# Transformer blocks: two attention mixers, convolutional FFN, gated delta rule and MLP

A Trainium2 kernel in Tile, and a series of changes to it. Each change is traced through the code, then its result is given.

The kernel keeps 512 tokens of 1024 features in one SBUF tile `x` of four 128-token blocks, which `deltanet` spills to DRAM and reloads, and runs an even mixer, an odd mixer, a convolutional FFN, a delta-rule mixer and an MLP over them. Dense products go through `mm3`, which takes each operand as a high and a low part and adds three TensorE matmuls in PSUM; weights stream through `wtile`. In `deltanet`, `_dn_qk` builds each head's matrices, `_dn_solve` inverts 32 by 32 triangular blocks, `_dn_post` joins them into 64-token chunks, and the generator `_dn_scan` carries the state over eight chunks, one per `next` after the first, for four heads at a time. PSUM is divided into the tags a to d with two slots each. Semaphores and slot hand-overs are generated from the tiles that each instruction reads and writes, so a tile whose slot is taken waits until every access to the previous owner has ended.

## The inputs

The reference program's inputs, by name, type and shape:

~~~text
x: float32 [1, 512, 1024]
norm_mix_pre: float32 [2, 1024]
norm_mix_post: float32 [2, 1024]
norm_ffn_pre: float32 [2, 1024]
norm_ffn_post: float32 [2, 1024]
even_w_in: float32 [1, 1024, 2216]
even_b_forget: float32 [1, 8]
even_q_norm: float32 [1, 384]
even_w_uq: float32 [1, 384, 768]
even_kv_norm: float32 [1, 256]
even_w_ukv: float32 [1, 256, 1024]
even_w_out: float32 [1, 1024, 1024]
odd_w_in: float32 [1, 1024, 3072]
odd_lambda_q1: float32 [1, 64]
odd_lambda_k1: float32 [1, 64]
odd_lambda_q2: float32 [1, 64]
odd_lambda_k2: float32 [1, 64]
odd_subln: float32 [1, 128]
odd_w_out: float32 [1, 1024, 1024]
ffn_w_up: float32 [2, 1024, 5632]
ffn_conv_w: float32 [2, 3, 2816]
ffn_conv_b: float32 [2, 2816]
ffn_w_down: float32 [2, 2816, 1024]
norm_mix_2: float32 [1, 1024]
norm_mlp_2: float32 [1, 1024]
norm_final_2: float32 [1024]
dn_w_in_2: float32 [1, 1024, 4112]
dn_conv_w_2: float32 [1, 4, 3072]
dn_a_log_2: float32 [1, 8]
dn_dt_bias_2: float32 [1, 8]
dn_norm_w_2: float32 [1, 128]
dn_w_out_2: float32 [1, 1024, 1024]
swa_w_qkv_2: float32 [0, 1024, 1280]
swa_b_qkv_2: float32 [0, 1280]
swa_sinks_2: float32 [0, 16]
swa_w_out_2: float32 [0, 1024, 1024]
swa_b_out_2: float32 [0, 1024]
rel_bias_2: float32 [32, 16]
mlp_w_up_2: float32 [1, 1024, 4096]
mlp_w_down_2: float32 [1, 4096, 1024]
~~~

## The kernel

This version passes the check below. Parts that the changes do not touch are left out, as marked.

~~~python
import math
from contextlib import ExitStack, contextmanager
import numpy as np
import concourse.bass as bass
import concourse.tile as tile
from concourse import mybir
F32 = mybir.dt.float32
F32R = mybir.dt.float32r
BF16 = mybir.dt.bfloat16
U8 = mybir.dt.uint8
AF = mybir.ActivationFunctionType
ALU = mybir.AluOpType
AX = mybir.AxisListType
PSUM = bass.MemoryType.PSUM
S = 512
D = 1024
P = 128
NT = S // P
KC = D // P
EPS = 1e-6
NEG = -1e30
DFF = 2816
NFF = DFF // P
DFF2 = 4096
LAMBDA_INIT = 0.8 - 0.6 * math.exp(-0.3 * 1)
class Kern:
    def __init__(self, nc, tc, a, ctx):
        self.nc, self.tc, self.a = nc, tc, a
        pool = lambda name, **kw: ctx.enter_context(tc.tile_pool(name=name, bufs=1, **kw))
        self.const = pool("const")
        self.hp = pool("hp")
        self.wp = pool("wp")
        self.small = pool("small")
        self.psum = pool("psum", space=PSUM)
        self.ident = self.const.tile([P, P], F32, name="ident")
        nc.sync.dma_start(self.ident, a["cst_ident"])
        self.eps = self.const.tile([P, 1], F32, name="eps")
        nc.vector.memset(self.eps, EPS)
        self.one = self.const.tile([P, 1], F32, name="one")
        nc.vector.memset(self.one, 1.0)
        self.dram = pool("dram", space=bass.MemoryType.DRAM)
        self.open_x()
        ctx.callback(self.close_x)
        self.lnexp()
        self.hT = None
    def open_x(self):
        self.xp = self.tc.alloc_tile_pool(name="xp", bufs=1, side="right", reuse_waits="tile")
        self.sp = self.xp
        self.x = self.xp.tile([P, NT, D], F32, name="x")
    def close_x(self):
        self.xp.release()
    def spill_x(self):
        self.xd = self.dram.tile([P, NT * D], F32, name="xd")
        self.nc.sync.dma_start(self.xd, self.x.rearrange("p t d -> p (t d)"))
        self.close_x()
    def reload_x(self):
        self.open_x()
        for t in range(NT):
            self.nc.sync.dma_start(self.x[:, t, :], self.xd[:, t * D:(t + 1) * D])
    def pool(self, name, **kw):
        return self.tc.tile_pool(name=name, bufs=1, reuse_waits="tile", **kw)
    def ps(self, tag, name="ps"):
        return self.psum.tile([P, 512], F32, tag=tag, name=name, bufs=2)
    def scr(self, name="scr"):
        return self.sp.tile([P, D], F32, tag="scr", name=name, bufs=2)
    @contextmanager
    def smalls(self, pool):
        kept, self.small = self.small, pool
        yield pool
        self.small = kept
    def sm(self, shape, name, bufs=2):
        return self.small.tile(shape, F32, tag=name, name=name, bufs=bufs)
    def gain(self, row, n=D):
        g = self.sp.tile([P, D], F32, tag="gain", name="gain", bufs=2)
        self.nc.scalar.dma_start(g[:, :n], row.partition_broadcast(P))
        return g
    def split(self, hi, lo, src):
        self.nc.scalar.copy(hi, src)
        self.nc.vector.tensor_tensor(lo, src, hi.bitcast(F32), ALU.subtract)
    def wtile(self, src, n=1024):
        raw = self.wp.tile([P, 1024], F32, tag="raw", name="raw", bufs=2)
        hi = self.wp.tile([P, 1024], F32R, tag="whi", name="whi", bufs=4)
        lo = self.wp.tile([P, 1024], F32R, tag="wlo", name="wlo", bufs=4)
        self.nc.sync.dma_start(raw[:, :n], src)
        self.split(hi[:, :n], lo[:, :n], raw[:, :n])
        return hi, lo
    def mm3(self, out, lhs, rhs, start, stop):
        mm = self.nc.tensor.matmul
        mm(out, lhs[0], rhs[0], start=start, stop=False)
        mm(out, lhs[0], rhs[1], start=False, stop=False)
        return mm(out, lhs[1], rhs[0], start=False, stop=stop)
    def lnexp(self):
        self.tc.keep_in_program_order(self.nc.scalar.preload_act_table_set("natural_log_exp_and_others"))
    def rstd(self, ss, n, name="rstd"):
        return self.rsqrt_ln(ss, n, int(ss.shape[1]), name)
    def new_hT(self):
        hi = self.hp.tile([P, KC, S], F32R, tag="hhi", name="hhi")
        lo = self.hp.tile([P, KC, S], F32R, tag="hlo", name="hlo")
        self.hT = (hi, lo)
    def prenorm(self, t, gain):
        nc = self.nc
        hi, lo = self.hT
        scr = self.scr("nrm")
        ss = self.sm([P, 1], "pn_ss")
        nc.scalar.activation(scr, self.x[:, t, :], AF.Square, accum_out=ss)
        r = self.rstd(ss, D, "pn_r")
        nc.vector.scalar_tensor_tensor(scr, self.x[:, t, :], r, gain, ALU.mult, ALU.mult)
        for half in range(2):
            pt = self.ps("ac"[half] if t < 2 else "bd"[half], "pn_t")
# ... lines 110 to 116 left out
    def postnorm_add(self, t, ps, gain):
        nc = self.nc
        scr = self.scr("post")
        ss = self.sm([P, 2], "po_ss")
        for h in range(2):
            nc.scalar.activation(scr[:, h * 512:(h + 1) * 512], ps[h], AF.Square, accum_out=ss[:, h:h + 1])
        st = self.sm([P, 1], "po_st")
        nc.vector.tensor_tensor(st, ss[:, 0:1], ss[:, 1:2], ALU.add)
        r = self.rstd(st, D, "po_r")
        for h in range(2):
            c = slice(h * 512, (h + 1) * 512)
            nc.vector.scalar_tensor_tensor(scr[:, c], ps[h], r, gain[:, c], ALU.mult, ALU.mult)
            nc.vector.tensor_tensor(self.x[:, t, c], self.x[:, t, c], scr[:, c], ALU.add)
    def plain_add(self, t, ps):
        for h in range(2):
            c = slice(h * 512, (h + 1) * 512)
            self.nc.vector.tensor_tensor(self.x[:, t, c], ps[h], self.x[:, t, c], ALU.add)
    def proj_A(self, ps, w, M, nk, rhs, cols=slice(0, S), woff=0):
        whi, wlo = w
        for k in range(nk):
            sl = slice(woff + k * M, woff + (k + 1) * M)
            self.mm3(ps[:M, cols], (whi[:, sl], wlo[:, sl]), (rhs[0][:, k, cols], rhs[1][:, k, cols]),
                     k == 0, k == nk - 1)
    def proj_A_group(self, ws, M, nk, rhs, pss):
        for half in range(2):
            for w, ps in zip(ws, pss):
                self.proj_A(ps, w, M, nk, rhs, slice(half * 256, half * 256 + 256))
    def proj_B(self, ps, t, ws, kper, N, lhs, nk=KC):
        tok = slice(t * P, (t + 1) * P)
        for k in range(nk):
            whi, wlo = ws[k // kper]
            sl = slice((k % kper) * N, (k % kper + 1) * N)
            self.mm3(ps[:, :N], (lhs[0][:, k, tok], lhs[1][:, k, tok]), (whi[:, sl], wlo[:, sl]),
                     k == 0, k == nk - 1)
    def proj_out(self, act, nk, wsrc, finish, tail=3, after=None):
        ps = [[self.ps(tags[t // 2], "o") for t in range(NT)] for tags in ("ab", "cd")]
        first = []
        def mms(k, t, h, w):
            hi, lo = act(k)
            tok = slice(t * P, (t + 1) * P)
            c = slice(h * 512, (h + 1) * 512)
            return self.mm3(ps[h][t], (hi[:, tok], lo[:, tok]), (w[0][:, c], w[1][:, c]), k == 0, k == nk - 1)
# ... lines 159 to 176 left out
    def transpose_P(self, PT, Pt, qb, name):
        nc = self.nc
        n = qb + 1
        pt = self.ps("b", name)
        for kb in range(n):
            nc.tensor.transpose(pt[:, kb * P:(kb + 1) * P], Pt[:, kb * P:(kb + 1) * P], self.ident)
        dst = PT[:, 0:n, qb * P:(qb + 1) * P]
        src = pt[:, :n * P].rearrange("p (k q) -> p k q", k=n)
        if qb % 2 == 0:
            nc.scalar.copy(dst, src)
        else:
            nc.vector.tensor_copy(dst, src)
    def softmax_head(self, pp, qT, kT, PT):
        nc = self.nc
        for qb in range(NT):
# ... lines 192 to 197 left out
            Pt = pp.tile([P, S], F32, tag="P", name="P", bufs=3)
            den = self.sm([P, 1], "den")
            nc.scalar.activation(Pt[:, :n], ps[:, :n], AF.Exp, bias=nmax, accum_out=den)
            rden = self.sm([P, 1], "rden")
            nc.vector.reciprocal(rden, den)
            nc.vector.tensor_scalar(Pt[:, :n], Pt[:, :n], rden, None, ALU.mult)
            self.transpose_P(PT, Pt, qb, "ptr")
    def pv_pair(self, po, j, v, vcol, PT):
        for kb in range(NT):
            self.nc.tensor.matmul(po[64 * j:64 * j + 64, kb * P:], v[:, kb, vcol:vcol + 64], PT[:, kb, kb * P:],
                                  start=kb == 0, stop=kb == NT - 1)
    def even_mixer(self, gain_post, after_block):
        nc, a = self.nc, self.a
        with self.pool("ev_o") as op_:
            oT = op_.tile([P, 8, S], F32, name="oT")
            with self.pool("ev") as pp, self.smalls(pp):
                self._even_attention(pp, oT)
            with self.pool("ev_w") as wo:
                ohi = wo.tile([P, 8, S], F32R, name="ohi")
                olo = wo.tile([P, 8, S], F32R, name="olo")
                for c in range(8):
                    self.split(ohi[:, c, :], olo[:, c, :], oT[:, c, :])
                def fin(t, ps):
                    self.postnorm_add(t, ps, gain_post)
                    after_block(t)
                self.proj_out(lambda k: (ohi[:, k, :], olo[:, k, :]), 8, lambda k: a["ev_wout"][k], fin)
    def _even_attention(self, pp, oT):
        nc, a = self.nc, self.a
        hT = self.hT
        mm = nc.tensor.matmul
        tab = pp.tile([P, S], F32, name="rope")
        nc.scalar.dma_start(tab, a["cst_rope"])
        rows = pp.tile([P, S], F32, name="rows")
        cpos, cneg, lf, krope = rows[0:8, :], rows[32:40, :], rows[64:72, :], rows[96:128, :]
        mask = pp.tile([P, P], F32, name="mask")
        nc.scalar.dma_start(mask, a["cst_mask"])
        self.maskb = pp.tile([P, P], BF16, name="maskb")
        nc.vector.tensor_copy(self.maskb, mask)
        self.identb = pp.tile([P, P], BF16, name="identb")
        nc.vector.tensor_copy(self.identb, self.ident)
        bf = pp.tile([P, 1], F32, name="bf")
        nc.scalar.dma_start(bf[64:72, :], a["ev_bf"])
        ws = [self.wtile(a["ev_wv"][i]) for i in range(4)]
        fv = pp.tile([P, NT, 512], F32, tag="v", name="fv", bufs=2)
# ... lines 242 to 252 left out
        G = slice(64, 72)
# ... lines 254 to 262 left out
        lft = pp.tile([P, NT * 8], F32, name="lft")
# ... lines 264 to 271 left out
        def qk_tiles():
            q = pp.tile([P, 2, S], F32, tag="q2", name="q2", bufs=2)
            k = pp.tile([P, 2, S], F32, tag="k2", name="k2", bufs=2)
            return q, k
        def attend(i, q, k, K, v, chunk):
            po = self.ps("d", "pv")
            PTs = []
            for j in range(2):
                PT = pp.tile([P, NT, S], F32, tag="PT", name="PT", bufs=2)
                self.softmax_head(pp, q[:K, j, :], k[:K, j, :], PT)
                PTs.append(PT)
            for j in range(2):
                self.pv_pair(po, j, v, (2 * i + j) * 64, PTs[j])
            nc.vector.tensor_copy(oT[:, chunk, :], po)
# ... lines 286 to 300 left out
        cT = (pp.tile([P, 5, S], F32R, name="chi"), pp.tile([P, 5, S], F32R, name="clo"))
        for c0, n, name, nw in ((0, 3, "ev_wcq", 4), (3, 2, "ev_wckv", 2)):
            W = n * P
# ... lines 304 to 320 left out
        mv = pp.tile([P, NT, 512], F32, tag="v", name="mv", bufs=2)
# ... lines 322 to 326 left out
        for i in range(4):
# ... lines 328 to 334 left out
            for j in range(2):
                pq = self.ps("c", "uq")
                self.proj_A(pq, w, P, 3, cq, woff=384 * j)
                nc.scalar.mul(q[0:64, j, :], pq[0:64, :], scale)
                tt = self.scr("rt")
                nc.vector.tensor_tensor(tt[64:96, 0:S], pq[64:96, :], tab[64:96, :], ALU.mult)
                nc.vector.tensor_tensor(tt[64:96, S:2 * S], pq[96:128, :], tab[96:128, :], ALU.mult)
                nc.gpsimd.tensor_tensor(q[64:96, j, :], tt[64:96, 0:S], tt[64:96, S:2 * S], ALU.add)
            attend(i, q, k, 96, mv, 4 + i)
    def odd_mixer(self, gain_post, after_block):
        nc, a = self.nc, self.a
        with self.pool("od_o") as op_:
            ohi = op_.tile([P, 8, S], F32R, name="ohi")
            olo = op_.tile([P, 8, S], F32R, name="olo")
            with self.pool("od") as pp, self.smalls(pp):
                self._odd_attention(pp, ohi, olo)
            def fin(t, ps):
                self.postnorm_add(t, ps, gain_post)
                after_block(t)
            self.proj_out(lambda k: (ohi[:, k, :], olo[:, k, :]), 8, lambda k: a["od_wout"][k], fin)
    def _odd_attention(self, pp, ohi, olo):
        nc, a = self.nc, self.a
        hT = self.hT
        mm = nc.tensor.matmul
        base = pp.tile([P, S], F32, name="abase")
        nc.scalar.dma_start(base, a["cst_dist"])
        lv = pp.tile([P, 4, 64], F32, name="lv")
        nc.scalar.dma_start(lv, a["od_lam"].partition_broadcast(P))
        sub = pp.tile([P, 1], F32, name="sub")
# ... lines 364 to 366 left out
        lp = pp.tile([P, 2, 64], F32, name="lp")
# ... lines 368 to 373 left out
        v = pp.tile([P, NT, D], F32, name="v")
# ... lines 375 to 380 left out
        for h in range(8):
            q = pp.tile([P, S], F32, tag="q", name="q", bufs=2)
            k = pp.tile([P, S], F32, tag="k", name="k", bufs=2)
# ... lines 384 to 389 left out
            bias = pp.tile([P, S], F32, tag="bias", name="bias", bufs=2)
            nc.gpsimd.tensor_scalar(bias, base, -(2.0 ** -(h + 1)), None, ALU.mult)
            PT = pp.tile([P, NT, S], F32, tag="PT", name="PT", bufs=2)
            r1s = self.sm([P, NT], "r1s", 2)
            for qb in range(NT):
# ... lines 395 to 397 left out
                for m in range(2):
# ... lines 399 to 401 left out
                    L = pp.tile([P, S], F32, tag=f"L{m}", name=f"L{m}", bufs=2)
# ... lines 403 to 420 left out
            o = pp.tile([P, NT, P], F32, tag="o", name="o", bufs=2)
            sq = pp.tile([P, NT, P], F32, tag="osq", name="osq", bufs=1)
# ... lines 423 to 433 left out
            nc.vector.scalar_tensor_tensor(olo[:, h, :], pt, sub, ohi.bitcast(F32)[:, h, :], ALU.mult, ALU.subtract)
    def rsqrt_ln(self, ss, n, w, name="rl"):
        nc = self.nc
        u = self.sm([P, w], name + "u", 2)
        y = self.sm([P, w], name + "y", 2)
        t = self.sm([P, w], name + "t", 2)
        nc.vector.tensor_scalar(u, ss, 1.0 / n, EPS, ALU.mult, ALU.add)
        nc.scalar.activation(y, u, AF.Ln)
        nc.scalar.activation(y, y, AF.Exp, scale=-0.5)
        nc.vector.tensor_tensor(t, y, y, ALU.mult)
        nc.vector.scalar_tensor_tensor(t, t, -0.5, u, ALU.mult, ALU.mult)
        nc.vector.scalar_tensor_tensor(y, t, 1.5, y, ALU.add, ALU.mult)
        return y
    def conv_ffn(self, l, gain_post, after_block):
        nc, a = self.nc, self.a
        with self.pool(f"ff{l}") as pp:
            cw = pp.tile([P, NFF, 4], F32, name="cw")
            nc.scalar.dma_start(cw, a["ff_conv"][l])
            ahi = pp.tile([P, NFF, S], F32R, name="ahi")
            alo = pp.tile([P, NFF, S], F32R, name="alo")
            for j in range(NFF):
                pg, pv = self.ps("a", "gate"), self.ps("b", "val")
                ws = [self.wtile(a["ff_wup"][l, 2 * j]), self.wtile(a["ff_wup"][l, 2 * j + 1])]
                if j == 0:
                    self.proj_A_group(ws, P, KC, self.hT, (pg, pv))
                else:
                    self.proj_A(pg, ws[0], P, KC, self.hT)
                    self.proj_A(pv, ws[1], P, KC, self.hT)
                c = pp.tile([P, S], F32, tag="cv", name="cv", bufs=2)
                nc.scalar.activation(c, pg, AF.Identity, bias=cw[:, j, 3:4], scale=cw[:, j, 2:3])
                for sft in (1, 2):
                    nc.vector.scalar_tensor_tensor(c[:, sft:], pg[:, :S - sft], cw[:, j, 2 - sft:3 - sft], c[:, sft:],
                                                   ALU.mult, ALU.add)
                nc.scalar.activation(c, c, AF.Gelu_apprx_tanh)
                if j == NFF - 1:
                    self.lnexp()
                nc.vector.tensor_tensor(c, c, pv, ALU.mult)
                self.split(ahi[:, j, :], alo[:, j, :], c)
            def fin(t, ps):
                self.postnorm_add(t, ps, gain_post)
                after_block(t)
            self.proj_out(lambda k: (ahi[:, k, :], alo[:, k, :]), NFF, lambda k: a["ff_wdown"][l, k], fin)
    def deltanet(self, after_block):
        nc, a = self.nc, self.a
        self.spill_x()
        with self.pool("dn_o") as op_:
            u = op_.tile([P, NT, 8, P], F32, name="u")
            rq = op_.tile([P, NT, 8], F32, name="rq")
            with self.pool("dn_t") as tp, self.pool("dn") as pp, self.smalls(pp):
                st = self._dn_gates(tp, pp)
                st.update(u=u, rq=rq)
                hd = [dict(h=h) for h in range(8)]
                for d in hd[:4]:
                    self._dn_qk(tp, pp, st, d)
                self._dn_solve(tp, st, hd[:4])
                for d in hd[:4]:
                    self._dn_v(tp, pp, st, d)
                for i in range(4):
                    self._dn_qk(tp, pp, st, hd[4 + i])
                    self._dn_post(tp, pp, st, hd[i])
                scan = self._dn_scan(pp, st, hd[:4], 0)
                next(scan)
                self._dn_solve(tp, st, hd[4:])
                for d in hd[4:]:
                    self._dn_v(tp, pp, st, d)
                    next(scan)
                    next(scan)
                ws = [self.wtile(a["dn_wz"][i]) for i in range(4)]
                for t in range(NT):
                    self._dn_post(tp, pp, st, hd[4 + t])
                    self._dn_gate(tp, st, t, 0, ws)
                scan = self._dn_scan(pp, st, hd[4:], 1)
                next(scan)
                ws = [self.wtile(a["dn_wz"][4 + i]) for i in range(4)]
                for t in range(NT):
                    next(scan)
                    next(scan)
                    self._dn_gate(tp, st, t, 1, ws)
            self.reload_x()
            self._dn_finish(u, after_block)
    def _dn_gates(self, tp, pp):
        nc, a = self.nc, self.a
        mm = nc.tensor.matmul
        st = {}
        t64 = tp.tile([P, 4, P], F32, tag="dm", name="t64")
        nc.scalar.dma_start(t64, a["cst_t64"])
        st["mask"] = pp.tile([P, P], F32, name="dmask")
        nc.scalar.dma_start(st["mask"], a["cst_dmask"])
        lev = tp.tile([P, P], F32, tag="junk", name="levf")
        nc.scalar.dma_start(lev, a["cst_lev"])
        st["lev"] = pp.tile([P, P], U8, name="lev")
# ... lines 525 to 527 left out
        st["sel"] = pp.tile([40, 8], F32R, name="sel")
        nc.scalar.copy(st["sel"], seln)
        st["cw"] = pp.tile([P, 24, 4], F32, name="dcw")
        nc.scalar.dma_start(st["cw"], a["dn_conv"])
        gv = pp.tile([P, 2, 8], F32, name="gv")
        nc.scalar.dma_start(gv, a["dn_gv"].partition_broadcast(P))
        ps = self.ps("c", "ba")
        self.proj_A(ps, self.wtile(a["dn_wba"], 8 * 40), 40, KC, self.hT)
        ba = tp.tile([P, S], F32, tag="qkv", name="ba", bufs=4)
        nc.scalar.copy(ba[0:40, :], ps[0:40, :])
        pt = self.ps("b", "bat")
        for t in range(NT):
            nc.tensor.transpose(pt[:, t * 40:t * 40 + 40], ba[0:40, t * P:(t + 1) * P], self.ident[0:40, 0:40])
        pt3 = pt[:, 0:160].rearrange("p (t c) -> p t c", t=NT)
        W = NT * 8
        def sm(name):
            return pp.tile([P, NT, 8], F32, name=name)
        pieces = tp.tile([P, 16, NT, 8], F32, tag="qkv", name="pieces", bufs=4)
        taken = []
        def tmp(name):
            taken.append(name)
            return pieces[:, len(taken) - 1, :, :]
        def soft(y, sign, out):
            e = tmp("sp_e%d" % (sign > 0))
            nc.vector.scalar_tensor_tensor(e, y, -1.0, y, ALU.mult, ALU.max)
            nc.scalar.activation(e, e, AF.Exp, scale=-1.0)
            nc.scalar.activation(e, e, AF.Ln, bias=self.one)
            nc.vector.tensor_scalar(out, y, sign, 0.0, ALU.mult, ALU.max)
            nc.vector.tensor_tensor(out, out, e, ALU.add)
        yb, ya, sp = tmp("yb"), tmp("ya"), tmp("sp")
        nlb = sm("nlb")
        nc.vector.tensor_copy(yb, pt3[:, :, 0:8])
        soft(yb, -1.0, nlb)
        nc.vector.tensor_tensor(ya, pt3[:, :, 32:40], gv[:, 1:2, :].to_broadcast([P, NT, 8]), ALU.add)
        soft(ya, 1.0, sp)
        ea = tmp("ea")[:, 0:1, :]
        nc.scalar.activation(ea, gv[:, 0:1, :], AF.Exp)
        g = tmp("g")
        nc.vector.scalar_tensor_tensor(g, sp, -1.0, ea.to_broadcast([P, NT, 8]), ALU.mult, ALU.mult)
        gf = g.rearrange("p t h -> p (t h)")
        pg = self.ps("a", "gc")
        for i in range(4):
            mm(pg[:, i * W:(i + 1) * W], t64[:, i, :], gf, start=True, stop=True)
        gc, kd, gl = sm("gcs"), sm("kd"), pp.tile([P, 2, NT, 8], F32, name="gl")
        nc.vector.tensor_copy(gc.rearrange("p t h -> p (t h)"), pg[:, 0:W])
        nc.vector.tensor_tensor(kd.rearrange("p t h -> p (t h)"), pg[:, W:2 * W], gc.rearrange("p t h -> p (t h)"), ALU.subtract)
        nc.scalar.activation(gl.rearrange("p c t h -> p (c t h)"), pg[:, 2 * W:4 * W], AF.Exp)
        eg = sm("eg")
        nc.scalar.activation(eg, gc, AF.Exp)
        rows = pp.tile([40, S], F32R, name="gcrows")
# ... lines 578 to 585 left out
    def _dn_conv(self, tp, st, h, i):
        nc, cw = self.nc, st["cw"]
        blk = 8 * i + h
        ps = self.ps("c", "dproj")
        self.proj_A(ps, self.wtile(self.a["dn_wqkv"][3 * h + i]), P, KC, self.hT)
        c = tp.tile([P, S], F32, tag="qkv", name="qkv", bufs=4)
        nc.scalar.mul(c, ps, cw[:, blk, 3:4])
        for s in (1, 2, 3):
            nc.vector.scalar_tensor_tensor(c[:, s:], ps[:, :S - s], cw[:, blk, 3 - s:4 - s], c[:, s:], ALU.mult, ALU.add)
        nc.scalar.activation(c, c, AF.Silu)
        return c
    def _dn_qk(self, tp, pp, st, d):
        nc = self.nc
        mm = nc.tensor.matmul
        h = d["h"]
        b4 = lambda ap: ap.unsqueeze(2).to_broadcast([P, NT, P])
        v3 = lambda ap: ap.rearrange("p (t d) -> p t d", t=NT)
        qT = self._dn_conv(tp, st, h, 0)
        kT = self._dn_conv(tp, st, h, 1)
        self.lnexp()
        ss = self.sm([P, 2, NT], "dss", 2)
        pq = self.ps("b", "qt")
        for t in range(NT):
            nc.tensor.transpose(pq[:, t * P:(t + 1) * P], qT[:, t * P:(t + 1) * P], self.ident)
        pk = self.ps("a", "kt")
        for t in range(NT):
            nc.tensor.transpose(pk[:, t * P:(t + 1) * P], kT[:, t * P:(t + 1) * P], self.ident)
        ktok = pp.tile([P, NT, P], F32, tag="ktok", name="ktok", bufs=8)
        nc.scalar.copy(ktok, v3(pk))
        for i, src in enumerate((v3(pq), ktok)):
            junk = tp.tile([P, NT, P], F32, tag="junk", name="junk", bufs=1)
            nc.scalar.activation(junk, src, AF.Square)
            nc.vector.tensor_reduce(ss[:, i, :], junk, axis=AX.X, op=ALU.add)
        nc.vector.tensor_scalar(ss[:, 0, :], ss[:, 0, :], float(P), EPS * P - EPS, ALU.mult, ALU.add)
        r = self.rsqrt_ln(ss[:, 0, :], 1, NT, "dq")
        nc.vector.tensor_copy(st["rq"][:, :, h], r)
        lk, lrho, ikd, gsub, nk = (self.sm([P, NT], n, b) for n, b in (("lk", 2), ("lrho", 2), ("ikd", 8), ("gsub", 2), ("nk", 8)))
        nc.scalar.activation(lk, ss[:, 1, :], AF.Ln, bias=self.eps)
        nc.vector.scalar_tensor_tensor(lrho, lk, -1.0, st["nlb"][:, :, h], ALU.mult, ALU.subtract)
        nc.scalar.activation(nk, lk, AF.Exp, scale=0.5)
        nc.vector.tensor_tensor(ikd, st["kd"][:, :, h], lrho, ALU.add)
        nc.scalar.activation(ikd, ikd, AF.Exp)
        nc.vector.tensor_tensor(gsub, st["gc"][:, :, h], lrho, ALU.subtract)
        pb = self.ps("b", "gcb")
        mm(pb, st["sel"][:, h:h + 1].to_broadcast([40, P]), st["rows"], start=True, stop=True)
        dm = tp.tile([P, NT, P], F32, tag="dm", name="dm")
        nc.vector.tensor_tensor(dm, v3(pb), b4(gsub), ALU.subtract)
        nc.gpsimd.tensor_tensor(dm, dm, st["mask"].unsqueeze(1).to_broadcast([P, NT, P]), ALU.add)
        nc.scalar.activation(dm, dm, AF.Exp)
        wq = pp.tile([P, NT, 4, 64], F32, tag="wq", name="wq", bufs=8)
        eq = tp.tile([P, NT, P], F32, tag="junk", name="eq", bufs=1)
        nc.scalar.activation(eq, v3(pb), AF.Exp)
        nc.gpsimd.tensor_tensor(wq[:, :, 1:3, :], qT.rearrange("p (t c s) -> p t c s", t=NT, c=2),
                                eq.rearrange("p t (c s) -> p t c s", c=2), ALU.mult)
        pkk, pkq = self.ps("a", "kk"), self.ps("b", "kq")
        for t in range(NT):
            c = slice(t * P, (t + 1) * P)
            mm(pkk[:, c], kT[:, c], kT[:, c], start=True, stop=True)
            mm(pkq[:, c], kT[:, c], qT[:, c], start=True, stop=True)
        N = pp.tile([P, NT, P], F32, tag="N", name="N", bufs=5)
        nc.vector.scalar_tensor_tensor(N.rearrange("p t d -> p (t d)"), pkk, -1.0, dm.rearrange("p t d -> p (t d)"), ALU.mult, ALU.mult)
        attn = pp.tile([P, NT, 64], F32, tag="attn", name="attn", bufs=8)
        for c in range(2):
            r = slice(64 * c, 64 * c + 64)
            nc.vector.tensor_tensor(attn[r], v3(pkq)[r, :, 64 * c:64 * c + 64], dm[r, :, 64 * c:64 * c + 64], ALU.mult)
        nd = self.dram.tile([P, NT * P], F32, tag="nd", name="nd", bufs=8)
        nc.sync.dma_start(nd, N.rearrange("p t d -> p (t d)"))
        d.update(wq=wq, attn=attn, ktok=ktok, N=N, nd=nd, ikd=ikd, nk=nk)
    def _dn_v(self, tp, pp, st, d):
        nc = self.nc
        vT = self._dn_conv(tp, st, d["h"], 2)
        pv = self.ps("a", "vt")
        for t in range(NT):
            nc.tensor.transpose(pv[:, t * P:(t + 1) * P], vT[:, t * P:(t + 1) * P], self.ident)
        vn = pp.tile([P, NT, P], F32, tag="vn", name="vn", bufs=4)
        nc.vector.tensor_tensor(vn, pv.rearrange("p (t d) -> p t d", t=NT), d["nk"].unsqueeze(2).to_broadcast([P, NT, P]), ALU.mult)
        d["vn"] = vn
    def _dn_solve(self, tp, st, heads):
        nc = self.nc
        n = 16 * len(heads)
        A = tp.tile([n, 32, 32], F32, tag="A", name="A")
        V = tp.tile([n, 32, 32], F32, tag="V", name="V")
        for i, d in enumerate(heads):
            for t in range(NT):
                src = bass.AP(tensor=d["nd"].tensor, offset=d["nd"].offset + P * t,
                              ap=[[32 * S + 32, 4], [S, 32], [1, 32]])
                nc.sync.dma_start(A[16 * i + 4 * t:16 * i + 4 * t + 4], src)
        nc.gpsimd.memset(V, 0.0)
        nc.gpsimd.memset(V.rearrange("p r c -> p (r c)")[:, 0:1024:33], 1.0)
        for j in range(31):
            for eng, c0, c1 in ((nc.gpsimd, 0, min(j + 1, 10)), (nc.vector, 10, j + 1)):
                m, w = 31 - j, c1 - c0
                if w <= 0:
                    continue
                tmp = tp.tile([n, 128 if c0 else 224], F32, tag="stmp%d" % c0, name="stmp", bufs=1)
                t3 = tmp[:, 0:m * w].rearrange("p (i c) -> p i c", c=w)
                eng.tensor_tensor(t3, A[:, j, j + 1:].unsqueeze(2).to_broadcast([n, m, w]),
                                  V[:, j:j + 1, c0:c1].to_broadcast([n, m, w]), ALU.mult)
                eng.tensor_tensor(V[:, j + 1:, c0:c1], V[:, j + 1:, c0:c1], t3, ALU.add)
        vd = self.dram.tile([n, 1024], F32, tag="vd", name="vd", bufs=2)
        nc.sync.dma_start(vd, V.rearrange("p r c -> p (r c)"))
        for i, d in enumerate(heads):
            d["vd"] = vd[16 * i:16 * i + 16].rearrange("(t b) (r c) -> b r t c", b=4, r=32)
    def _dn_post(self, tp, pp, st, d):
        nc = self.nc
        mm = nc.tensor.matmul
        h, N = d["h"], d["N"]
        v3 = lambda ap: ap.rearrange("p (t d) -> p t d", t=NT)
        b4 = lambda ap: ap.unsqueeze(2).to_broadcast([P, NT, P])
        def big(tag):
            return tp.tile([P, NT, P], F32, tag=tag, name=tag, bufs=2)
        def each(ps, f):
            for t in range(NT):
                f(ps[:, t * P:(t + 1) * P], t)
        T, U, Ue = big("T"), big("U"), big("Ue")
        nc.gpsimd.memset(T, 0.0)
        for b in range(4):
            nc.sync.dma_start(T[32 * b:32 * b + 32, :, 32 * b:32 * b + 32], d["vd"][b])
        pu = self.ps("b", "U")
        each(pu, lambda o, t: nc.tensor.transpose(o, T[:, t, :], self.ident))
        nc.scalar.copy(U, v3(pu))
        pz = self.ps("a", "Z")
        each(pz, lambda o, t: mm(o, N[:, t, :], T[:, t, :], start=True, stop=True))
        nc.scalar.copy(T, v3(pz))
        py = self.ps("b", "Y")
        each(py, lambda o, t: mm(o, T[:, t, :], U[:, t, :], start=True, stop=True))
        nc.vector.copy_predicated(U, st["lev"].unsqueeze(1).to_broadcast([P, NT, P]), v3(py))
        nc.gpsimd.tensor_tensor(Ue, U, b4(st["eg"][:, :, h]), ALU.mult)
        pu = self.ps("a", "u")
        each(pu, lambda o, t: mm(o, U[:, t, :], d["vn"][:, t, :], start=True, stop=True))
        nc.scalar.copy(st["u"][:, :, h, :], v3(pu))
        pw = self.ps("b", "w")
        each(pw, lambda o, t: mm(o, d["ktok"][:, t, :], Ue[:, t, :], start=True, stop=True))
        nc.vector.tensor_copy(d["wq"][:, :, 0:4:3, :], pw.rearrange("p (t c s) -> p t c s", t=NT, c=2))
        nc.gpsimd.tensor_tensor(d["ktok"], d["ktok"], b4(d["ikd"]), ALU.mult)
    def _dn_scan(self, pp, st, heads, grp):
        nc = self.nc
        mm = nc.tensor.matmul
        u = st["u"]
        hs = slice(4 * grp, 4 * grp + 4)
        state = None
        yield
        for c in range(8):
            t, par = c // 2, c % 2
            r = slice(64 * par, 64 * par + 64)
            ro = slice(64 - 64 * par, 128 - 64 * par)
            if state is not None:
                sg = pp.tile([P, 4, P], F32, tag="Sg", name="Sg", bufs=1)
                nc.gpsimd.tensor_tensor(sg, state, st["gl"][:, par, t, hs].unsqueeze(2).to_broadcast([P, 4, P]), ALU.mult)
            p1 = self.ps("d", "ws")
            p13 = p1.rearrange("p (h d) -> p h d", h=4)
            if state is not None:
                for i in range(4):
                    wq = heads[i]["wq"]
                    mm(p1[:, i * P:(i + 1) * P], wq[:, t, 2 * par:2 * par + 2, :].rearrange("p c s -> p (c s)"), state[:, i, :],
                       start=i == 0, stop=False, skip_group_check=True)
                nc.vector.tensor_tensor(u[r, t, hs, :], u[r, t, hs, :], p13[r], ALU.subtract)
            dv = lambda i: u[r, t, 4 * grp + i, :]
            if c < 7:
                p2 = self.ps("d", "ds")
                for i in range(4):
                    mm(p2[:, i * P:(i + 1) * P], heads[i]["ktok"][r, t, :], dv(i), start=True, stop=True)
            for i in range(4):
                mm(p1[ro, i * P:(i + 1) * P], heads[i]["attn"][r, t, :], dv(i), start=state is None and i == 0, stop=i == 3,
                   skip_group_check=True)
            if c < 7:
                new = pp.tile([P, 4, P], F32, tag="state", name="state", bufs=2)
                if state is None:
                    nc.vector.tensor_copy(new, p2.rearrange("p (h d) -> p h d", h=4))
                else:
                    nc.vector.tensor_tensor(new, p2.rearrange("p (h d) -> p h d", h=4), sg, ALU.add)
                state = new
            nc.scalar.copy(u[r, t, hs, :], p13[ro])
            yield
    def _dn_gate(self, tp, st, t, half, ws):
        nc = self.nc
        hs = slice(4 * half, 4 * half + 4)
        ps = self.ps("c", "z")
        self.proj_B(ps, t, ws, 2, 512, self.hT)
        z = tp.tile([P, 4, P], F32, tag="qkv", name="z", bufs=4)
        nc.scalar.activation(z, ps.rearrange("p (h d) -> p h d", h=4), AF.Silu)
        self.lnexp()
        uv = st["u"][:, t, hs, :]
        junk = tp.tile([P, 4, P], F32, tag="junk", name="zj")
        nc.scalar.activation(junk, uv, AF.Square)
        ss = self.sm([P, 4], "dz_ss", 2)
        nc.vector.tensor_reduce(ss, junk, axis=AX.X, op=ALU.add)
        rq = st["rq"][:, t, hs]
        nc.vector.tensor_tensor(ss, ss, rq, ALU.mult)
        nc.vector.tensor_tensor(ss, ss, rq, ALU.mult)
        r = self.rsqrt_ln(ss, P, 4, "dz")
        nc.vector.tensor_tensor(r, r, rq, ALU.mult)
        nc.vector.tensor_tensor(z, z, r.unsqueeze(2).to_broadcast([P, 4, P]), ALU.mult)
        nc.gpsimd.tensor_tensor(uv, uv, z, ALU.mult)
    def _dn_finish(self, u, after_block):
        nc, a = self.nc, self.a
        with self.pool("dn_z") as zp:
            nw = zp.tile([P, 1], F32, name="dnw")
            nc.scalar.dma_start(nw, a["dn_nw"])
            ohi = zp.tile([P, 8, S], F32R, name="dohi")
            olo = zp.tile([P, 8, S], F32R, name="dolo")
            for t in range(NT):
                for half in range(2):
                    pt = self.ps("ab"[half], "ozt")
                    for j in range(4):
                        nc.tensor.transpose(pt[:, j * P:(j + 1) * P], u[:, t, half * 4 + j, :], self.ident)
                    v = pt.rearrange("p (j q) -> p j q", j=4)
                    sl = (slice(None), slice(half * 4, half * 4 + 4), slice(t * P, (t + 1) * P))
                    nc.scalar.mul(ohi[sl], v, nw)
                    nc.vector.scalar_tensor_tensor(olo[sl], v, nw, ohi.bitcast(F32)[sl], ALU.mult, ALU.subtract)
            def fin(t, ps):
                self.plain_add(t, ps)
                after_block(t)
            self.proj_out(lambda k: (ohi[:, k, :], olo[:, k, :]), 8, lambda k: a["dn_wout"][k], fin)
    def mlp(self, after_block):
        nc, a = self.nc, self.a
        with self.pool("mlp") as pp:
            for part in range(2):
                hi = pp.tile([P, 16, S], F32R, tag="mhi", name="mhi", bufs=1)
                lo = pp.tile([P, 16, S], F32R, tag="mlo", name="mlo", bufs=1)
                for j in range(0, 16, 2):
# ... lines 807 to 813 left out
                    for i in range(2):
                        r = pp.tile([P, S], F32, tag="relu", name="relu", bufs=3)
# ... lines 816 to 818 left out
                def fin(t, ps):
                    self.plain_add(t, ps)
                    if part == 1:
                        after_block(t)
                self.proj_out(lambda k: (hi[:, k, :], lo[:, k, :]), 16, lambda k: a["ml_wdown"][part * 16 + k], fin)
def build(nc, tc, a):
    with ExitStack() as ctx:
        K = Kern(nc, tc, a, ctx)
        for t in range(NT):
            nc.sync.dma_start(K.x[:, t, :], a["x"][t * P:(t + 1) * P, :])
        def later(i):
            st = {}
            def f(t):
                if t == 0:
                    K.new_hT()
                    st["g"] = K.gain(a["g_pre"][i])
                K.prenorm(t, st["g"])
            return f
# ... lines 837 to 845 left out
        def final(t):
            y = K.scr("y")
            ss = K.sm([P, 1], "pn_ss")
            nc.scalar.activation(y, K.x[:, t, :], AF.Square, accum_out=ss)
            r = K.rstd(ss, D, "pn_r")
            nc.vector.scalar_tensor_tensor(y, K.x[:, t, :], r, gf, ALU.mult, ALU.mult)
            nc.sync.dma_start(a["out"][t * P:(t + 1) * P, :], y)
        K.mlp(final)
def pack_A(w, cols):
    w = w[:, cols]
    k = w.shape[0] // P
    return np.ascontiguousarray(w.reshape(k, P, -1).transpose(1, 0, 2)).reshape(P, -1)
def pack_B(w, kper):
    k = w.shape[0] // P
    n = w.shape[1]
    return np.ascontiguousarray(w.reshape(k // kper, kper, P, n).transpose(0, 2, 1, 3)).reshape(k // kper, P, kper * n)
# ... lines 862 to 945 left out
def kernel(**inputs):
    import concourse.bacc as bacc
    from concourse.bass_utils import run_bass_kernel_spmd
    arrays = pack(inputs)
    nc = bacc.Bacc("TRN2", target_bir_lowering=False, num_devices=1)
    a = {k: nc.dram_tensor("in_" + k, v.shape, mybir.dt.from_np(v.dtype), kind="ExternalInput").ap() for k, v in arrays.items()}
    a["out"] = nc.dram_tensor("out_0", (S, D), F32, kind="ExternalOutput").ap()
    with tile.TileContext(nc) as tc:
        build(nc, tc, a)
    r = run_bass_kernel_spmd(nc, [{"in_" + k: v for k, v in arrays.items()}], core_ids=[0])
    return r.results[0]["out_0"].reshape(1, S, D)
~~~

## The check

Each version is built for the chip and then run in the instruction-level simulator with its race detector on. The run must end, and the outputs must be finite and agree with the reference within bounds. A version can fail by a data race (a PSUM bank conflict among them), a semaphore race, a deadlock, NaN or inf, wrong values, a read of memory that it has not written, or a refusal by the build. The simulator fills memory that was never written with NaN and refuses most reads of bytes that still belong to an earlier tile. Tile gives a tile its slot at its first write; tiles of one tag take their slots in the order in which the code first writes them, while other ready work may be reordered; a deadlock over slots is found when the kernel is built.

## Change 1, to the kernel above

~~~diff
--- before.py
+++ after.py
@@ -642,7 +642,7 @@
             c = slice(t * P, (t + 1) * P)
             mm(pkk[:, c], kT[:, c], kT[:, c], start=True, stop=True)
             mm(pkq[:, c], kT[:, c], qT[:, c], start=True, stop=True)
-        N = pp.tile([P, NT, P], F32, tag="N", name="N", bufs=5)
+        N = pp.tile([P, NT, P], F32, tag="N", name="N", bufs=4)
         nc.vector.scalar_tensor_tensor(N.rearrange("p t d -> p (t d)"), pkk, -1.0, dm.rearrange("p t d -> p (t d)"), ALU.mult, ALU.mult)
         attn = pp.tile([P, NT, 64], F32, tag="attn", name="attn", bufs=8)
         for c in range(2):
@@ -673,15 +673,11 @@
         nc.gpsimd.memset(V, 0.0)
         nc.gpsimd.memset(V.rearrange("p r c -> p (r c)")[:, 0:1024:33], 1.0)
         for j in range(31):
-            for eng, c0, c1 in ((nc.gpsimd, 0, min(j + 1, 10)), (nc.vector, 10, j + 1)):
-                m, w = 31 - j, c1 - c0
-                if w <= 0:
-                    continue
-                tmp = tp.tile([n, 128 if c0 else 224], F32, tag="stmp%d" % c0, name="stmp", bufs=1)
-                t3 = tmp[:, 0:m * w].rearrange("p (i c) -> p i c", c=w)
-                eng.tensor_tensor(t3, A[:, j, j + 1:].unsqueeze(2).to_broadcast([n, m, w]),
-                                  V[:, j:j + 1, c0:c1].to_broadcast([n, m, w]), ALU.mult)
-                eng.tensor_tensor(V[:, j + 1:, c0:c1], V[:, j + 1:, c0:c1], t3, ALU.add)
+            m, w = 31 - j, j + 1
+            tmp = tp.tile([n, 256], F32, tag="stmp", name="stmp", bufs=2)
+            t3 = tmp[:, 0:m * w].rearrange("p (i c) -> p i c", c=w)
+            nc.vector.tensor_tensor(t3, A[:, j, w:].unsqueeze(2).to_broadcast([n, m, w]), V[:, j:w, 0:w].to_broadcast([n, m, w]), ALU.mult)
+            nc.vector.tensor_tensor(V[:, w:, 0:w], V[:, w:, 0:w], t3, ALU.add)
         vd = self.dram.tile([n, 1024], F32, tag="vd", name="vd", bufs=2)
         nc.sync.dma_start(vd, V.rearrange("p r c -> p (r c)"))
         for i, d in enumerate(heads):
~~~

The change gives N four slots instead of five and runs each elimination step of _dn_solve as one multiply and one add on VectorE, through a two-slot stmp tile of 256 columns. Two things are to be checked: whether the N of hd[4] can get a slot although _dn_qk writes it before _dn_post of hd[0] in the code, and whether m * w never exceeds stmp's width.

`_dn_qk` first writes N of hd[4] in its `nc.vector.scalar_tensor_tensor(N.rearrange(...` while the four slots hold N of hd[0] to hd[3]. The last reader of hd[0]'s N is `mm(o, N[:, t, :], T[:, t, :], ...)` in `_dn_post(hd[0])`, later in the code. That matmul needs T, which is filled from the first solve's `vd`, and a PSUM slot of tag a. Of a's two slots, hd[4]'s `pkk` keeps one until N is written; `kt` gave the other back after `nc.scalar.copy(ktok, v3(pk))`, so Z takes it. In tag b, `gcb` and `kq` are drained by dm, eq and attn, none of which reads N. Ready work may move ahead, so the matmul runs and frees the slot. Each later i repeats this with hd[i] and hd[4 + i].

In `_dn_solve`, m is 31 - j and w is j + 1, so they sum to 32. The product is 255 at j = 14, 256 at j = 15, 255 at j = 16 and 31 at both ends. It never exceeds the 256 columns.

Verdict: it passes the check.

Result: the version passed the check.

## Change 2, on top of change 1

~~~diff
--- before.py
+++ after.py
@@ -1,5 +1,5 @@
 import math
-from contextlib import ExitStack, contextmanager
+from contextlib import ExitStack
 import numpy as np
 import concourse.bass as bass
 import concourse.tile as tile
@@ -41,7 +41,6 @@
         self.dram = pool("dram", space=bass.MemoryType.DRAM)
         self.open_x()
         ctx.callback(self.close_x)
-        self.lnexp()
         self.hT = None
     def open_x(self):
         self.xp = self.tc.alloc_tile_pool(name="xp", bufs=1, side="right", reuse_waits="tile")
@@ -63,12 +62,7 @@
         return self.psum.tile([P, 512], F32, tag=tag, name=name, bufs=2)
     def scr(self, name="scr"):
         return self.sp.tile([P, D], F32, tag="scr", name=name, bufs=2)
-    @contextmanager
-    def smalls(self, pool):
-        kept, self.small = self.small, pool
-        yield pool
-        self.small = kept
-    def sm(self, shape, name, bufs=2):
+    def sm(self, shape, name, bufs=3):
         return self.small.tile(shape, F32, tag=name, name=name, bufs=bufs)
     def gain(self, row, n=D):
         g = self.sp.tile([P, D], F32, tag="gain", name="gain", bufs=2)
@@ -89,10 +83,13 @@
         mm(out, lhs[0], rhs[0], start=start, stop=False)
         mm(out, lhs[0], rhs[1], start=False, stop=False)
         return mm(out, lhs[1], rhs[0], start=False, stop=stop)
-    def lnexp(self):
-        self.tc.keep_in_program_order(self.nc.scalar.preload_act_table_set("natural_log_exp_and_others"))
     def rstd(self, ss, n, name="rstd"):
-        return self.rsqrt_ln(ss, n, int(ss.shape[1]), name)
+        shape = [P] + [int(s) for s in ss.shape[1:]]
+        t = self.sm(shape, name + "_s")
+        r = self.sm(shape, name)
+        self.nc.scalar.activation(t, ss, AF.Sqrt, bias=self.eps, scale=1.0 / n)
+        self.nc.vector.reciprocal(r, t)
+        return r
     def new_hT(self):
         hi = self.hp.tile([P, KC, S], F32R, tag="hhi", name="hhi")
         lo = self.hp.tile([P, KC, S], F32R, tag="hlo", name="hlo")
@@ -210,7 +207,7 @@
         nc, a = self.nc, self.a
         with self.pool("ev_o") as op_:
             oT = op_.tile([P, 8, S], F32, name="oT")
-            with self.pool("ev") as pp, self.smalls(pp):
+            with self.pool("ev") as pp:
                 self._even_attention(pp, oT)
             with self.pool("ev_w") as wo:
                 ohi = wo.tile([P, 8, S], F32R, name="ohi")
@@ -346,7 +343,7 @@
         with self.pool("od_o") as op_:
             ohi = op_.tile([P, 8, S], F32R, name="ohi")
             olo = op_.tile([P, 8, S], F32R, name="olo")
-            with self.pool("od") as pp, self.smalls(pp):
+            with self.pool("od") as pp:
                 self._odd_attention(pp, ohi, olo)
             def fin(t, ps):
                 self.postnorm_add(t, ps, gain_post)
@@ -465,8 +462,6 @@
                     nc.vector.scalar_tensor_tensor(c[:, sft:], pg[:, :S - sft], cw[:, j, 2 - sft:3 - sft], c[:, sft:],
                                                    ALU.mult, ALU.add)
                 nc.scalar.activation(c, c, AF.Gelu_apprx_tanh)
-                if j == NFF - 1:
-                    self.lnexp()
                 nc.vector.tensor_tensor(c, c, pv, ALU.mult)
                 self.split(ahi[:, j, :], alo[:, j, :], c)
             def fin(t, ps):
@@ -479,7 +474,7 @@
         with self.pool("dn_o") as op_:
             u = op_.tile([P, NT, 8, P], F32, name="u")
             rq = op_.tile([P, NT, 8], F32, name="rq")
-            with self.pool("dn_t") as tp, self.pool("dn") as pp, self.smalls(pp):
+            with self.pool("dn_t") as tp, self.pool("dn") as pp:
                 st = self._dn_gates(tp, pp)
                 st.update(u=u, rq=rq)
                 hd = [dict(h=h) for h in range(8)]
@@ -560,7 +555,7 @@
         soft(yb, -1.0, nlb)
         nc.vector.tensor_tensor(ya, pt3[:, :, 32:40], gv[:, 1:2, :].to_broadcast([P, NT, 8]), ALU.add)
         soft(ya, 1.0, sp)
-        ea = tmp("ea")[:, 0:1, :]
+        ea = tp.tile([P, 1, 8], F32, name="ea")
         nc.scalar.activation(ea, gv[:, 0:1, :], AF.Exp)
         g = tmp("g")
         nc.vector.scalar_tensor_tensor(g, sp, -1.0, ea.to_broadcast([P, NT, 8]), ALU.mult, ALU.mult)
@@ -602,7 +597,6 @@
         v3 = lambda ap: ap.rearrange("p (t d) -> p t d", t=NT)
         qT = self._dn_conv(tp, st, h, 0)
         kT = self._dn_conv(tp, st, h, 1)
-        self.lnexp()
         ss = self.sm([P, 2, NT], "dss", 2)
         pq = self.ps("b", "qt")
         for t in range(NT):
@@ -689,11 +683,11 @@
         v3 = lambda ap: ap.rearrange("p (t d) -> p t d", t=NT)
         b4 = lambda ap: ap.unsqueeze(2).to_broadcast([P, NT, P])
         def big(tag):
-            return tp.tile([P, NT, P], F32, tag=tag, name=tag, bufs=2)
+            return tp.tile([P, NT, P], F32, tag=tag, name=tag)
         def each(ps, f):
             for t in range(NT):
                 f(ps[:, t * P:(t + 1) * P], t)
-        T, U, Ue = big("T"), big("U"), big("Ue")
+        T, U, Z, Ue = big("T"), big("U"), big("Z"), big("Ue")
         nc.gpsimd.memset(T, 0.0)
         for b in range(4):
             nc.sync.dma_start(T[32 * b:32 * b + 32, :, 32 * b:32 * b + 32], d["vd"][b])
@@ -702,9 +696,9 @@
         nc.scalar.copy(U, v3(pu))
         pz = self.ps("a", "Z")
         each(pz, lambda o, t: mm(o, N[:, t, :], T[:, t, :], start=True, stop=True))
-        nc.scalar.copy(T, v3(pz))
+        nc.scalar.copy(Z, v3(pz))
         py = self.ps("b", "Y")
-        each(py, lambda o, t: mm(o, T[:, t, :], U[:, t, :], start=True, stop=True))
+        each(py, lambda o, t: mm(o, Z[:, t, :], U[:, t, :], start=True, stop=True))
         nc.vector.copy_predicated(U, st["lev"].unsqueeze(1).to_broadcast([P, NT, P]), v3(py))
         nc.gpsimd.tensor_tensor(Ue, U, b4(st["eg"][:, :, h]), ALU.mult)
         pu = self.ps("a", "u")
@@ -735,8 +729,11 @@
                     wq = heads[i]["wq"]
                     mm(p1[:, i * P:(i + 1) * P], wq[:, t, 2 * par:2 * par + 2, :].rearrange("p c s -> p (c s)"), state[:, i, :],
                        start=i == 0, stop=False, skip_group_check=True)
-                nc.vector.tensor_tensor(u[r, t, hs, :], u[r, t, hs, :], p13[r], ALU.subtract)
-            dv = lambda i: u[r, t, 4 * grp + i, :]
+                dl = pp.tile([P, 4, P], F32, tag="dl", name="dl", bufs=1)
+                nc.vector.tensor_tensor(dl[r], u[r, t, hs, :], p13[r], ALU.subtract)
+                dv = lambda i: dl[r, i, :]
+            else:
+                dv = lambda i: u[r, t, 4 * grp + i, :]
             if c < 7:
                 p2 = self.ps("d", "ds")
                 for i in range(4):
@@ -760,7 +757,6 @@
         self.proj_B(ps, t, ws, 2, 512, self.hT)
         z = tp.tile([P, 4, P], F32, tag="qkv", name="z", bufs=4)
         nc.scalar.activation(z, ps.rearrange("p (h d) -> p h d", h=4), AF.Silu)
-        self.lnexp()
         uv = st["u"][:, t, hs, :]
         junk = tp.tile([P, 4, P], F32, tag="junk", name="zj")
         nc.scalar.activation(junk, uv, AF.Square)
~~~

The change removes lnexp and smalls, computes rstd by Sqrt and reciprocal, adds tiles Z and ea, single-buffers T, U and Ue, and puts the scan's difference in dl. Two things are to be checked: whether dv reads only dl rows written in the same step before the one slot is rewritten, and whether successive _dn_post calls can hand on the single slots of T, U, Z and Ue.

A new `dl` is made at each of the steps c = 1 to 7, and `nc.vector.tensor_tensor(dl[r], ...)` writes its 64 partitions r for all four heads. `dv(i)` returns `dl[r, i, :]` and is called only in that step, by four `p2` matmuls (c < 7) and four `p1[ro]` matmuls, before the `yield`. At c = 0 it reads `u`. The rows outside r are never read. The next `dl` waits for those matmuls, which read ktok, attn and `dl` and nothing of the next step.

Every access to T, U, Z and Ue lies inside one `_dn_post` call. Their last readers are the matmuls into Z, u, Y and w respectively. PSUM b carries U, Y, w and PSUM a carries Z, u; each is drained by a copy in the same call, so a call finishes without its successor and frees all four slots.

Without `lnexp`, the page "ScalarE: Activation LUTs" of the Trainium skill still has the compiler place a table load before every activation that needs one.

Verdict: it passes the check.

Result: the version passed the check.

## Change 3, on top of change 2

~~~diff
--- before.py
+++ after.py
@@ -484,8 +484,8 @@
                 for d in hd[:4]:
                     self._dn_v(tp, pp, st, d)
                 for i in range(4):
+                    self._dn_post(tp, pp, st, hd[i])
                     self._dn_qk(tp, pp, st, hd[4 + i])
-                    self._dn_post(tp, pp, st, hd[i])
                 scan = self._dn_scan(pp, st, hd[:4], 0)
                 next(scan)
                 self._dn_solve(tp, st, hd[4:])
@@ -493,17 +493,15 @@
                     self._dn_v(tp, pp, st, d)
                     next(scan)
                     next(scan)
-                ws = [self.wtile(a["dn_wz"][i]) for i in range(4)]
-                for t in range(NT):
-                    self._dn_post(tp, pp, st, hd[4 + t])
-                    self._dn_gate(tp, st, t, 0, ws)
+                for d in hd[4:]:
+                    self._dn_post(tp, pp, st, d)
+                zs = {}
                 scan = self._dn_scan(pp, st, hd[4:], 1)
-                next(scan)
-                ws = [self.wtile(a["dn_wz"][4 + i]) for i in range(4)]
-                for t in range(NT):
-                    next(scan)
-                    next(scan)
-                    self._dn_gate(tp, st, t, 1, ws)
+                for half in range(2):
+                    ws = [self.wtile(a["dn_wz"][half * 4 + i]) for i in range(4)]
+                    for t in range(NT):
+                        next(scan)
+                        self._dn_gate(tp, st, t, half, ws)
             self.reload_x()
             self._dn_finish(u, after_block)
     def _dn_gates(self, tp, pp):
@@ -537,11 +535,8 @@
         W = NT * 8
         def sm(name):
             return pp.tile([P, NT, 8], F32, name=name)
-        pieces = tp.tile([P, 16, NT, 8], F32, tag="qkv", name="pieces", bufs=4)
-        taken = []
         def tmp(name):
-            taken.append(name)
-            return pieces[:, len(taken) - 1, :, :]
+            return tp.tile([P, NT, 8], F32, name=name)
         def soft(y, sign, out):
             e = tmp("sp_e%d" % (sign > 0))
             nc.vector.scalar_tensor_tensor(e, y, -1.0, y, ALU.mult, ALU.max)
~~~

The change puts _dn_post before _dn_qk, finishes all posts before the second scan, advances that scan once per _dn_gate call over both halves, and gives each tmp its own tile. Two things are to be checked: whether the tmp tiles fit in tp under distinct tags, and whether _dn_scan has finished the rows of u that each _dn_gate call reads.

`tmp` now makes `[P, NT, 8]` F32 tiles of 128 bytes per partition whose tag is their name. The printed names are yb, ya, sp, g, and from `"sp_e%d" % (sign > 0)` sp_e0 and sp_e1: six tags, 768 bytes. `_dn_gates` runs once, so each tag has one tile; none waits for another or overwrites it.

`_dn_scan` has a `yield` ahead of `for c in range(8)`, so the first `next` runs no step and k calls complete k - 1 steps. The new loop calls `next(scan)` 2 x 4 = 8 times, which completes c = 0 to 6. For half 0 the gates read heads 0 to 3, finished by the first scan's 1 + 8 calls. For half 1, t = 0 to 3 follow calls 5 to 8, with c finished up to 3, 4, 5 and 6. Token tile t needs c up to 2t + 1, that is 1, 3, 5 and 7.

At t = 3 step 7 is missing. Its `nc.scalar.copy(u[r, t, hs, :], p13[ro])` is never issued, so `u[64:128, 3, 4:8, :]` still holds `_dn_post`'s finite values. `_dn_gate` scales those, and tokens 448 to 511 come out wrong.

Verdict: it gives wrong values.

Result: the version gave wrong values.

~~~text
output 0 (1, 512, 1024): relative error 2.435e-01 (under 2e-2 is asked for); farthest at (0, 493, 615): 12.650336265563965 for -28.453161239624023
~~~

## Change 4, on top of change 2

~~~diff
--- before.py
+++ after.py
@@ -484,8 +484,8 @@
                 for d in hd[:4]:
                     self._dn_v(tp, pp, st, d)
                 for i in range(4):
+                    self._dn_post(tp, pp, st, hd[i])
                     self._dn_qk(tp, pp, st, hd[4 + i])
-                    self._dn_post(tp, pp, st, hd[i])
                 scan = self._dn_scan(pp, st, hd[:4], 0)
                 next(scan)
                 self._dn_solve(tp, st, hd[4:])
@@ -493,19 +493,23 @@
                     self._dn_v(tp, pp, st, d)
                     next(scan)
                     next(scan)
-                ws = [self.wtile(a["dn_wz"][i]) for i in range(4)]
-                for t in range(NT):
-                    self._dn_post(tp, pp, st, hd[4 + t])
-                    self._dn_gate(tp, st, t, 0, ws)
+                for d in hd[4:]:
+                    self._dn_post(tp, pp, st, d)
+                zs = {}
                 scan = self._dn_scan(pp, st, hd[4:], 1)
-                next(scan)
-                ws = [self.wtile(a["dn_wz"][4 + i]) for i in range(4)]
-                for t in range(NT):
-                    next(scan)
-                    next(scan)
-                    self._dn_gate(tp, st, t, 1, ws)
+                for half in range(2):
+                    ws = [self.wtile(a["dn_wz"][half * 4 + i]) for i in range(4)]
+                    for t in range(NT):
+                        next(scan, None)
+                        ps = self.ps("c", "z")
+                        self.proj_B(ps, t, ws, 2, 512, self.hT)
+                        z = pp.tile([P, 512], F32, tag=("N", "vn")[half], name="zs", bufs=4)
+                        nc.scalar.activation(z, ps, AF.Silu)
+                        zs[t, half] = z
+                for _ in scan:
+                    pass
             self.reload_x()
-            self._dn_finish(u, after_block)
+            self._dn_finish(st, u, zs, after_block)
     def _dn_gates(self, tp, pp):
         nc, a = self.nc, self.a
         mm = nc.tensor.matmul
@@ -537,11 +541,8 @@
         W = NT * 8
         def sm(name):
             return pp.tile([P, NT, 8], F32, name=name)
-        pieces = tp.tile([P, 16, NT, 8], F32, tag="qkv", name="pieces", bufs=4)
-        taken = []
         def tmp(name):
-            taken.append(name)
-            return pieces[:, len(taken) - 1, :, :]
+            return tp.tile([P, NT, 8], F32, name=name)
         def soft(y, sign, out):
             e = tmp("sp_e%d" % (sign > 0))
             nc.vector.scalar_tensor_tensor(e, y, -1.0, y, ALU.mult, ALU.max)
@@ -750,37 +751,33 @@
                 state = new
             nc.scalar.copy(u[r, t, hs, :], p13[ro])
             yield
-    def _dn_gate(self, tp, st, t, half, ws):
-        nc = self.nc
-        hs = slice(4 * half, 4 * half + 4)
-        ps = self.ps("c", "z")
-        self.proj_B(ps, t, ws, 2, 512, self.hT)
-        z = tp.tile([P, 4, P], F32, tag="qkv", name="z", bufs=4)
-        nc.scalar.activation(z, ps.rearrange("p (h d) -> p h d", h=4), AF.Silu)
-        uv = st["u"][:, t, hs, :]
-        junk = tp.tile([P, 4, P], F32, tag="junk", name="zj")
-        nc.scalar.activation(junk, uv, AF.Square)
-        ss = self.sm([P, 4], "dz_ss", 2)
-        nc.vector.tensor_reduce(ss, junk, axis=AX.X, op=ALU.add)
-        rq = st["rq"][:, t, hs]
-        nc.vector.tensor_tensor(ss, ss, rq, ALU.mult)
-        nc.vector.tensor_tensor(ss, ss, rq, ALU.mult)
-        r = self.rsqrt_ln(ss, P, 4, "dz")
-        nc.vector.tensor_tensor(r, r, rq, ALU.mult)
-        nc.vector.tensor_tensor(z, z, r.unsqueeze(2).to_broadcast([P, 4, P]), ALU.mult)
-        nc.gpsimd.tensor_tensor(uv, uv, z, ALU.mult)
-    def _dn_finish(self, u, after_block):
+    def _dn_finish(self, st, u, zs, after_block):
         nc, a = self.nc, self.a
         with self.pool("dn_z") as zp:
             nw = zp.tile([P, 1], F32, name="dnw")
             nc.scalar.dma_start(nw, a["dn_nw"])
             ohi = zp.tile([P, 8, S], F32R, name="dohi")
             olo = zp.tile([P, 8, S], F32R, name="dolo")
+            b8 = lambda ap: ap.unsqueeze(2).to_broadcast([P, 8, P])
             for t in range(NT):
+                s = self.scr("osq")
+                s3 = s.rearrange("p (h d) -> p h d", h=8)
+                nc.scalar.activation(s, u[:, t, :, :].rearrange("p h d -> p (h d)"), AF.Square)
+                ss = self.sm([P, 8], "dz_ss", 2)
+                nc.vector.tensor_reduce(ss, s3, axis=AX.X, op=ALU.add)
+                rq = st["rq"][:, t, :]
+                nc.vector.tensor_tensor(ss, ss, rq, ALU.mult)
+                nc.vector.tensor_tensor(ss, ss, rq, ALU.mult)
+                r = self.rsqrt_ln(ss, P, 8, "dz")
+                nc.vector.tensor_tensor(r, r, rq, ALU.mult)
+                nc.vector.tensor_tensor(s3, u[:, t, :, :], b8(r), ALU.mult)
                 for half in range(2):
+                    c = slice(half * 512, half * 512 + 512)
+                    nc.gpsimd.tensor_tensor(s[:, c], s[:, c], zs[t, half], ALU.mult)
                     pt = self.ps("ab"[half], "ozt")
                     for j in range(4):
-                        nc.tensor.transpose(pt[:, j * P:(j + 1) * P], u[:, t, half * 4 + j, :], self.ident)
+                        c = half * 4 + j
+                        nc.tensor.transpose(pt[:, j * P:(j + 1) * P], s[:, c * P:(c + 1) * P], self.ident)
                     v = pt.rearrange("p (j q) -> p j q", j=4)
                     sl = (slice(None), slice(half * 4, half * 4 + 4), slice(t * P, (t + 1) * P))
                     nc.scalar.mul(ohi[sl], v, nw)
~~~

The change stores the Silu projections in zs tiles from pp under tags N and vn, drains the second scan, and moves normalisation and gating from _dn_gate into _dn_finish. Two things are to be checked: whether the zs tiles still own their bytes when _dn_finish reads them, and whether the N and vn slots are free when the zs tiles are first written.

The `with` that holds `tp` and `pp` closes before `self.reload_x()`, and `_dn_finish` reads `zs[t, half]` after that. hp 32, wp 40, dn_o 16, tp 30 and pp 82 KB, tiles under 1 KB not counted, put pp's end past 200 of about 208 usable KB (the SBUF page of the Trainium skill). xp, with `side="right"`, takes back 176 to 208: x 16, scr 8, gain 8. With its tags laid out in code order, pp ends with vn 8, Sg 2, state 4 and dl 2, so vn starts between 184 and 192. scr, at 192 to 200 or mirrored at 184 to 192, lies over vn's zs tiles.

The N and vn slots are free at the first zs writes: their last readers are matmuls in the four earlier `_dn_post` calls.

With `reuse_waits="tile"`, the Square that first writes `s` there waits for those zs tiles' readers. The reader is `nc.gpsimd.tensor_tensor(s[:, c], s[:, c], zs[t, half], ALU.mult)`, which needs `s`: a circle. Without `s`, `ohi` is never complete, so the `mms` calls cannot all run. Four weights keep whi's four slots, the fifth and sixth fill raw's two, and the seventh load waits for ever.

Verdict: it deadlocks.

Result: the version deadlocked.

~~~text
DeadlockException: Deadlock detected!
Tile raw_13020 (needed by I-13023, InstDMACopy from kernel.py::78) is waiting for a slot of tag 'raw' (without tag= or offset=, a tile's tag is its name) of pool 'wp' (bufs=2); all of that tag's slots are held by raw_12984, raw_13014.
Tile whi_12985 (needed by I-12988, InstTensorCopy from kernel.py::72) is waiting for a slot of tag 'whi' (without tag= or offset=, a tile's tag is its name) of pool 'wp' (bufs=4); all of that tag's slots are held by whi_12865, whi_12871, whi_12925, whi_12955.
If the tiles on a line above must be live at the same time, raise bufs= for their tag or give some of them another tag.
  line 942, in kernel: with tile.TileContext(nc) as tc:
~~~
